# Hand-over of the low-half weight split from the Vector engine to Pool in the first block, and the ordering on `w_lo`

A Trainium2 kernel in raw Bass, reviewed for correctness before it was run.

## The reference

~~~python
import jax
import jax.numpy as jnp
from jax import lax
import numpy as np
D_MODEL = 1024
BATCH = 1
SEQ = 2048
DEPTH = 1
D_MIX = D_MODEL
HG_HEADS = 4
HG_DK = 64
HG_DV = 64
HG_WIDTH = HG_HEADS * HG_DV
HG_CHUNK = 64
POOL_WINDOWS = (2, 4, 8, 16)
POOL_GROUPS = len(POOL_WINDOWS)
POOL_GDIM = 64
POOL_WIDTH = POOL_GROUPS * POOL_GDIM
ATT_HEADS = 8
ATT_KV_HEADS = 2
ATT_HDIM = 64
ATT_WIDTH = ATT_HEADS * ATT_HDIM
WINDOW = 128
ATT_BLOCK = WINDOW
D_FF = 2816
CONV_WIDTH = 3
EPS = 1e-6
IN_COLS = (HG_HEADS * HG_DK, HG_HEADS * HG_DK, HG_WIDTH, HG_WIDTH, POOL_WIDTH,
           ATT_WIDTH, ATT_KV_HEADS * ATT_HDIM, ATT_KV_HEADS * ATT_HDIM)
IN_SPLITS = tuple(int(s) for s in np.cumsum(IN_COLS)[:-1])
D_IN = sum(IN_COLS)
kernel_name = 'hymba_style_hybrid_block'
def rms_norm(x, w):
    xf = x.astype(jnp.float32)
    y = xf * lax.rsqrt(jnp.mean(xf * xf, axis=-1, keepdims=True) + EPS)
    return (y * w.astype(jnp.float32)).astype(x.dtype)
def hgrn2_mixer(q, f_logit, i, gate, lb, norm_w):
    B, S, _ = q.shape
    dt = q.dtype
    f32 = jnp.float32
    qf = jax.nn.silu(q.astype(f32)) * HG_DK ** -0.5
    lb = lb.astype(f32)
    log_f = jnp.logaddexp(jnp.log(lb), jnp.log1p(-lb) + jax.nn.log_sigmoid(f_logit.astype(f32)))
    k = -jnp.expm1(log_f)
    n = S // HG_CHUNK
    def to_chunks(t, d):
        return t.reshape(B, n, HG_CHUNK, HG_HEADS, d).transpose(1, 0, 3, 2, 4)
    qc, kc, gc = to_chunks(qf, HG_DK), to_chunks(k, HG_DK), to_chunks(log_f, HG_DK)
    vc = to_chunks(i.astype(f32), HG_DV)
    causal = jnp.tril(jnp.ones((HG_CHUNK, HG_CHUNK), bool))[:, :, None]
    def step(state, inp):
        q_, k_, v_, g_ = inp
        b = jnp.cumsum(g_, axis=2)
        o_inter = jnp.einsum('bhck,bhkv->bhcv', q_ * jnp.exp(b), state)
        diff = b[:, :, :, None, :] - b[:, :, None, :, :]
        decay = jnp.where(causal, jnp.exp(jnp.where(causal, diff, 0.0)), 0.0)
        scores = jnp.einsum('bhik,bhjk,bhijk->bhij', q_, k_, decay)
        o = o_inter + jnp.einsum('bhij,bhjv->bhiv', scores, v_)
        b_last = b[:, :, -1:, :]
        state = (jnp.exp(b_last[:, :, 0, :])[..., None] * state
                 + jnp.einsum('bhck,bhcv->bhkv', k_ * jnp.exp(b_last - b), v_))
        return state, o
    s0 = jnp.zeros((B, HG_HEADS, HG_DK, HG_DV), f32)
    _, o = lax.scan(step, s0, (qc, kc, vc, gc))
    o = o.transpose(1, 0, 3, 2, 4).reshape(B, S, HG_HEADS, HG_DV)
    o = o * lax.rsqrt(jnp.mean(o * o, axis=-1, keepdims=True) + EPS) * norm_w.astype(f32)
    o = o * jax.nn.silu(gate.astype(f32).reshape(B, S, HG_HEADS, HG_DV))
    return o.reshape(B, S, HG_WIDTH).astype(dt)
def pool_mixer(v, w_grp, scale):
    B, S, _ = v.shape
    f32 = jnp.float32
    vf = v.astype(f32).reshape(B, S, POOL_GROUPS, POOL_GDIM)
    cs = jnp.pad(jnp.cumsum(vf, axis=1), ((0, 0), (1, 0), (0, 0), (0, 0)))
    t = jnp.arange(S)
    pooled = []
    for gi, w in enumerate(POOL_WINDOWS):
        lo = jnp.pad(cs[:, :S - w + 1, gi], ((0, 0), (w - 1, 0), (0, 0)))
        cnt = jnp.minimum(t + 1, w).astype(f32)[None, :, None]
        pooled.append((cs[:, 1:, gi] - lo) / cnt)
    pooled = jnp.stack(pooled, axis=2) - vf
    y = jnp.einsum('bsgc,gcd->bsgd', pooled, w_grp.astype(f32)).reshape(B, S, POOL_WIDTH)
    return (y * scale.astype(f32)).astype(v.dtype)
def sink_swa_attention(q, k, v, sinks):
    B, S, _ = q.shape
    f32 = jnp.float32
    nb = S // ATT_BLOCK
    G = ATT_HEADS // ATT_KV_HEADS
    qb = q.astype(f32).reshape(B, nb, ATT_BLOCK, ATT_KV_HEADS, G, ATT_HDIM)
    def band(t):
        t = t.astype(f32).reshape(B, S, ATT_KV_HEADS, ATT_HDIM)
        t = jnp.pad(t, ((0, 0), (ATT_BLOCK, 0), (0, 0), (0, 0)))
        t = t.reshape(B, nb + 1, ATT_BLOCK, ATT_KV_HEADS, ATT_HDIM)
        return jnp.concatenate([t[:, :-1], t[:, 1:]], axis=2)
    kb, vb = band(k), band(v)
    s = jnp.einsum('bnqhgd,bnkhd->bnhgqk', qb, kb) * ATT_HDIM ** -0.5
    qi = jnp.arange(ATT_BLOCK)[:, None] + ATT_BLOCK
    kj = jnp.arange(2 * ATT_BLOCK)[None, :]
    rel = qi - kj
    in_window = (rel >= 0) & (rel < WINDOW)
    blk = jnp.arange(nb)[:, None, None]
    valid = in_window[None] & ((blk > 0) | (kj[None] >= ATT_BLOCK))
    s = jnp.where(valid[None, :, None, None], s, -jnp.inf)
    sink = sinks.astype(f32).reshape(ATT_KV_HEADS, G)[None, None, :, :, None, None]
    m = jnp.maximum(jnp.max(s, axis=-1, keepdims=True), sink)
    p = jnp.exp(s - m)
    denom = jnp.sum(p, axis=-1, keepdims=True) + jnp.exp(sink - m)
    o = jnp.einsum('bnhgqk,bnkhd->bnqhgd', p / denom, vb)
    return o.reshape(B, S, ATT_WIDTH).astype(q.dtype)
def conv_ffn(h, w_up, conv_w, conv_b, w_down):
    u = h @ w_up
    u = lax.conv_general_dilated(u, conv_w[:, None, :], window_strides=(1,),
                                 padding=[(CONV_WIDTH - 1, 0)],
                                 dimension_numbers=('NWC', 'WIO', 'NWC'),
                                 feature_group_count=2 * D_FF) + conv_b
    gate, val = jnp.split(u, 2, axis=-1)
    return (jax.nn.gelu(gate, approximate=True) * val) @ w_down
def setup_inputs(seed: int = 0) -> dict:
    key = jax.random.key(seed)
    ks = jax.random.split(key, 20)
    def nrm(k, shape, scale):
        return jax.random.normal(k, shape, jnp.float32) * scale
    return {
        'x': nrm(ks[0], (BATCH, SEQ, D_MODEL), 1.0),
        'c': nrm(ks[1], (BATCH, D_MODEL), 1.0),
        'w_ada': nrm(ks[2], (DEPTH, D_MODEL, 6 * D_MODEL), D_MODEL ** -0.5),
        'b_ada': nrm(ks[3], (DEPTH, 6 * D_MODEL), 0.01),
        'g_pre_mix': 1.0 + nrm(ks[4], (DEPTH, D_MODEL), 0.1),
        'g_post_mix': 1.0 + nrm(ks[5], (DEPTH, D_MODEL), 0.1),
        'w_in': nrm(ks[6], (DEPTH, D_MODEL, D_IN), D_MODEL ** -0.5),
        'hg_lb_logits': nrm(ks[7], (DEPTH, HG_HEADS * HG_DK), 1.0),
        'hg_norm': 1.0 + nrm(ks[8], (DEPTH, HG_DV), 0.1),
        'pool_w': nrm(ks[9], (DEPTH, POOL_GROUPS, POOL_GDIM, POOL_GDIM), POOL_GDIM ** -0.5),
        'pool_scale': 1.0 + nrm(ks[10], (DEPTH, POOL_WIDTH), 0.1),
        'attn_sinks': nrm(ks[11], (DEPTH, ATT_HEADS), 1.0),
        'w_out': nrm(ks[12], (DEPTH, D_MIX, D_MODEL), D_MIX ** -0.5),
        'g_pre_ffn': 1.0 + nrm(ks[13], (DEPTH, D_MODEL), 0.1),
        'g_post_ffn': 1.0 + nrm(ks[14], (DEPTH, D_MODEL), 0.1),
        'w_up': nrm(ks[15], (DEPTH, D_MODEL, 2 * D_FF), D_MODEL ** -0.5),
        'conv_w': nrm(ks[16], (DEPTH, CONV_WIDTH, 2 * D_FF), CONV_WIDTH ** -0.5),
        'conv_b': nrm(ks[17], (DEPTH, 2 * D_FF), 0.01),
        'w_down': nrm(ks[18], (DEPTH, D_FF, D_MODEL), D_FF ** -0.5),
    }
def reference(x, c, w_ada, b_ada, g_pre_mix, g_post_mix, w_in, hg_lb_logits, hg_norm,
              pool_w, pool_scale, attn_sinks, w_out, g_pre_ffn, g_post_ffn, w_up,
              conv_w, conv_b, w_down):
    lb_all = jnp.cumsum(jax.nn.softmax(hg_lb_logits.astype(jnp.float32), axis=0), axis=0)
    lb_all = lb_all - lb_all[0:1]
    c_act = jax.nn.silu(c)
    for l in range(DEPTH):
        mod = c_act @ w_ada[l] + b_ada[l]
        sh1, sc1, gt1, sh2, sc2, gt2 = jnp.split(mod[:, None, :], 6, axis=-1)
        h = rms_norm(x, g_pre_mix[l]) * (1.0 + sc1) + sh1
        hq, hf, hi, hgate, pv, aq, ak, av = jnp.split(h @ w_in[l], IN_SPLITS, axis=-1)
        o_a = hgrn2_mixer(hq, hf, hi, hgate, lb_all[l], hg_norm[l])
        o_b = pool_mixer(pv, pool_w[l], pool_scale[l])
        o_c = sink_swa_attention(aq, ak, av, attn_sinks[l])
        mix = jnp.concatenate([o_a, o_b, o_c], axis=-1) @ w_out[l]
        x = x + gt1 * rms_norm(mix, g_post_mix[l])
        h = rms_norm(x, g_pre_ffn[l]) * (1.0 + sc2) + sh2
        y = conv_ffn(h, w_up[l], conv_w[l], conv_b[l], w_down[l])
        x = x + gt2 * rms_norm(y, g_post_ffn[l])
    return x
_drawn_inputs = setup_inputs
def setup_inputs(seed=0):
    import zlib
    import numpy as np
    out = dict(_drawn_inputs(seed))
    spreads = {}
    factors = {'b_ada': 3.644, 'attn_sinks': 8.0, 'conv_b': 8.0}
    for name, (base, spread) in spreads.items():
        noise = np.random.default_rng([zlib.crc32(name.encode()), seed]).standard_normal(out[name].shape)
        drawn = base * np.exp(spread * noise) if base else spread * noise
        out[name] = jnp.asarray(drawn.astype(out[name].dtype))
    for name, factor in factors.items():
        out[name] = (out[name] * factor).astype(out[name].dtype)
    return out
~~~

## The kernel before

This version failed with a semaphore race:

~~~text
SemaphoreRace: Pool (I-847) increments semaphore 121:w_lo from 4 to 5 and is not ordered after SP (I-90)'s wait for it >= 4, which can be met by DVE (I-8201) (incremented it to 3), DVE (I-8203) (incremented it to 4) and also by DVE (I-8201) (incremented it to 3) and this update: on hardware the wait may pass after either.
~~~

Parts that the change does not touch are left out, as marked.

~~~python
import concourse.bass as bass
from concourse import mybir
from contextlib import ExitStack
P = 128
D = 1024
S = 2048
BT = 512
NB = S // BT
TT = BT // P
KD = D // P
DIN = 2048
FF = 2816
NFF = FF // P
FH = (8, 8, 6)
J0 = (0, 8, 16)
HH, HD = 4, 64
CH = 64
NC = BT // CH
AH, AD = 8, 64
WIN = 128
NEG = -3.0e38
EPS = 1e-6
LEVELS = (32, 16, 8, 4, 2, 1)
E_ = 16 + BT
UK = 8
RING = 4
IN_PAIRS = (2, 0, 4, 14, 8, 10, 12, 6)
U_IN, U_OUT = 16, 8
U_UP = tuple(2 * n for n in FH)
OFF_OUT = U_IN
OFF_UP = tuple(U_IN + U_OUT + sum(U_UP[:f]) + KD * f for f in range(3))
OFF_DN = tuple(OFF_UP[f] + U_UP[f] for f in range(3))
UNITS = OFF_DN[2] + KD
OUT_K = ((2, 3), (0, 1), (4, 5), (6, 7))
DN_K = (((0, 1), (2, 3), (4, 5), (6, 7)),) * 2 + (((0, 1), (2,), (3, 4), (5,)),)
E_IN = U_IN
E_DN0 = E_IN + U_UP[0]
E_UP = (E_IN, E_DN0 + 2 * TT, E_DN0 + 2 * TT + U_UP[1])
EVACS = E_UP[2] + U_UP[2]
G_BANKS = (6, 7, 6, 7)
ADA_SETS = 6 * D // 512
ADA_PRE = 4
ADA_AFTER = {2 * i: 4 + i for i in range(8)}
ADA_SLOT = ((0, 1), (2, 3), (4, 5), (6, 7), (0, 1), (2, 3), (8, 0), (1, 2), (3, 8), (0, 1), (8, 0), (1, 0))
ADA_BANK = 3
# ... lines 46 to 48 left out
ACT_STEPS, DVE_STEPS, UP_STEPS, POOL_STEPS = 28, 88, 16, 17
# ... lines 50 to 62 left out
def hymba_block(nc, x, c, w_ada, b_ada, g_pre_mix, g_post_mix, w_in, hg_norm, pool_w, pool_scale,
# ... lines 64 to 66 left out
    ALU = mybir.AluOpType
    ACT = mybir.ActivationFunctionType
    AX = mybir.AxisListType.X
# ... lines 70 to 77 left out
    split_w = nc.dram_tensor("split_w", [UNITS, P, 2, UK * P], fp32, kind="Internal").ap()
    ctx = ExitStack()
    with ctx:
        def sb(name, shape, dt=fp32, at=ctx):
            return at.enter_context(nc.sbuf_tensor(name, shape, dt))
        def sem(name):
            return ctx.enter_context(nc.semaphore(name))
# ... lines 85 to 89 left out
        XT = sb("XT", [P, TT, D])
        T32 = sb("T32", [P, 2, BT])
        G = sb("G", [P, 2, D])
# ... lines 93 to 98 left out
        VT = sb("VT", [P, 91])
        CW = sb("CW", [P, 4, 2 * NFF])
        MOD = sb("MOD", [P, 48])
        AB = sb("AB", [P, 2, 2, KD])
        GC = sb("GC", [P, 2, KD])
        cact = sb("cact", [P, KD])
        CA = sb("CA", [P, KD, 32])
# ... lines 106 to 110 left out
        PW = sb("PW", [P, 2, P])
# ... lines 112 to 119 left out
        KT = sb("KT", [P, 2, WIN + BT])
        VA = sb("VA", [P, TT + 1, P])
        PVc = sb("PVc", [P, 2, 16])
        SS = sb("SS", [P, NC + 1, 2, HD])
        EB = sb("EB", [P, 2, NC])
# ... lines 125 to 127 left out
        XN = sb("XN", [P, TT, D], fp32, nrm)
# ... lines 129 to 132 left out
        GT = mb("GT", [P, TT, 256])
        KDT = mb("KDT", [P, TT, 256])
        O = mb("O", [P, TT, 256])
        R = mb("R", [P, 2, BT])
        fst = ExitStack()
        F = sb("F", [P, 2, BT], fp32, fst)
        fst.close()
        PV = mb("PV", [P, 2, 16 + BT])
        Q = mb("Q", [P, 2, BT])
        K = mb("K", [P, 2, BT])
        B = mb("B", [P, 2, BT])
        A = mb("A", [P, TT, HH, P])
        VH = mb("VH", [P, TT, 256])
        T1 = mb("T1", [P, 2, BT])
        T2 = mb("T2", [P, 2, BT])
        QE = mb("QE", [P, 2, BT])
        AQ = mb("AQ", [P, AH // 2, BT])
        early = ExitStack()
        UT = sb("UT", [P, 3, BT], fp32, early)
        KG = sb("KG", [P, 2, BT], fp32, early)
        ZB = sb("ZB", [P, 2, 2 * BT], fp32, early)
        ZR = sb("ZR", [P, 2, 2 * TT, P], fp32, early)
        early.close()
        late = ExitStack()
        SM = sb("SM", [P, 3, 4, 2 * WIN], fp32, late)
        PT = sb("PT", [P, 2, 2, 4, P], fp32, late)
# ... lines 159 to 163 left out
        XN_ = fb("XN_place", [P, TT, D])
        pTh = fb("pTh", [P, FH[0], BT], f32r)
        pTl = fb("pTl", [P, FH[0], BT], f32r)
        Y = fb("Y", [P, TT, D])
# ... lines 168 to 172 left out
        XN__ = sb("XN_place2", [P, TT, D], fp32, pre)
        sb("PV_place", [P, 2, 16 + BT], fp32, pre)
        AWQK = sb("AWQK", [P, 4, 512], fp32, pre)
# ... lines 176 to 179 left out
        AWT = sb("AWT", [P, 4, 512], fp32, pre)
        pre.close()
        gk = ExitStack()
        AWG = sb("AWG", [P, 4, 512], fp32, gk)
        gk.close()
        quarter = lambda y: y.rearrange("p (k n) -> p k n", n=512)
        AW = (quarter(XT[:, 0:2, :].rearrange("p t d -> p (t d)")), quarter(XT[:, 2:4, :].rearrange("p t d -> p (t d)")),
              quarter(A[:].rearrange("p t h n -> p (t h n)")), AQ[:], quarter(ZB[:].rearrange("p a n -> p (a n)")),
              quarter(ZR[:].rearrange("p a b n -> p (a b n)")), AWQK[:], AWT[:], AWG[:])
        DG = AWQK[:].rearrange("p k (a n) -> p (k a) n", n=P)
        RB = lambda e: G[:, e % 4 // 2, (e % 2) * 512:(e % 2) * 512 + 512]
        ada_bank = lambda e: e if e < ADA_PRE else ADA_BANK
        unit_bank = lambda u, first: u % ADA_BANK if first else u % RING
        ps = ctx.enter_context(nc.psum_tensor("ps", [P, 8, 512], fp32))
        names = """ada0 ada1 ada2 ada3 ada4 ada5 ada6 ada7 ada8 ada_taken ada_col ident_ready params2 mod_read ab_ready next_loaded next_sq next_r raw0 raw1 w_hi w_lo unit_done ada_mm params const_ready stage_tr stage_taken cact_ready dg_ready
          g_mm g_taken x_loaded out_stored prep_r xn_ready prep_tr t32_ready t32_split acc_taken softplus logk k_ready qk_ready
          b_ready q_softplus q_sub q_exp q_ready bexp qe_ready kdd kdexp kd_ready lev_sub lev_exp z_ready level_mm level_taken
# ... lines 197 to 210 left out
        def _(sp):
            def rows(dst, p0, src, n):
                sp.dma_start(stage[p0:p0 + n, dst, :], src.rearrange("l (r q) -> (l r) q", q=P)).then_inc(s["params"], 16)
            rows(0, 82, c, 8)
            rows(0, 0, b_ada, 48)
            rows(0, 48, g_pre_mix, 8)
            rows(0, 56, g_post_mix, 8)
            rows(0, 64, g_pre_ffn, 8)
            rows(0, 72, g_post_ffn, 8)
            rows(0, 80, pool_scale, 2)
            for a in range(2):
                sp.dma_start(stage[90:91, 0, 64 * a:64 * a + 64], hg_norm[:]).then_inc(s["params"], 16)
            def load(slot, src, kt):
                sp.dma_start(raw[:, slot, 0:kt, :], src).then_inc(s[f"raw{slot}"], 16)
            def load_ada(e, h):
                slot, _ = ada_use(e, h)
                sp.dma_start(AW[slot], w_ada_d[:, 4 * h:4 * h + 4, e * 512:e * 512 + 512]).then_inc(s[f"ada{slot}"], 16)
            def load_set(e):
                load_ada(e, 0)
                load_ada(e, 1)
            load_set(0)
            sp.dma_start(XN[:], x_d[0:BT, :].rearrange("(t p) d -> p t d", p=P)).then_inc(s["next_loaded"], 16)
            load_set(1)
            load(0, w_in_d[:, :, IN_PAIRS[0] * P:IN_PAIRS[0] * P + 256], KD)
            load_set(2)
            load_set(3)
            load(1, w_in_d[:, :, IN_PAIRS[1] * P:IN_PAIRS[1] * P + 256], KD)
            sp.dma_start(stage[0:88, 1, :], conv_w[0, 0:2, :].rearrange("t (r q) -> (t r) q", q=P)).then_inc(s["params2"], 16)
            sp.dma_start(stage[0:44, 2, :], conv_w[0, 2:3, :].rearrange("t (r q) -> (t r) q", q=P)).then_inc(s["params2"], 16)
            sp.dma_start(stage[44:88, 2, :], conv_b.rearrange("l (r q) -> (l r) q", q=P)).then_inc(s["params2"], 16)
            sp.dma_start(sink[:], attn_sinks.to_broadcast([P, AH])).then_inc(s["params2"], 16)
            for a in range(2):
                sp.dma_start(PW32[64 * a:64 * a + 64, :, :],
                             pool_w[0, a::2, :, :].rearrange("g c d -> c g d")).then_inc(s["params2"], 16)
            for e in (4, 5):
                sp.wait_ge(s["ada_mm"], e - 3)
                load_set(e)
            sp.sem_inc(s["out_stored"], 64)
            def width(u):
                return place(u)[2] if not place(u)[0] else UK * P
            def keep(u, row=None):
                n = 2 * UK * P if width(u) == UK * P else width(u)
                dst = split_w[u if row is None else row]
                src = wt[:, u % RING, :, :, :].rearrange("p a k n -> p a (k n)").bitcast(fp32)
                if n == 2 * UK * P:
                    sp.dma_start(dst, src).then_inc(s[f"kept{u % RING}"], 16)
                else:
                    sp.dma_start(dst[:, :, 0:n], src[:, :, 0:n]).then_inc(s[f"kept{u % RING}"], 16)
            def rows_of(u, i=None):
                src = split_w[u:u + 1] if i is None else split_w[ds(i * 4 + u, 1)]
                return src.rearrange("u p a n -> p (u a) n")
            def fetch(u, i=None, n=UK * P):
                dst = wt[:, u % RING, :, :, :].rearrange("p a k n -> p a (k n)").bitcast(fp32)
                sp.dma_start(dst[:, :, 0:n], rows_of(u, i)[:, :, 0:n]).then_inc(s[f"pair{u % RING}"], 16)
            def load_x(b):
                sp.wait_ge(s["out_stored"], b * 64 + 64)
                if isinstance(b, int):
                    sp.wait_ge(s["ada_mm"], ADA_SETS)
                sp.dma_start(XT[:], x_d[ds(b * BT, BT), :].rearrange("(t p) d -> p t d", p=P))\
                  .then_inc(s["x_loaded"], 16)
            def load_next(b):
                sp.wait_ge(s["prep_tr"], b * 16 + 16)
                sp.dma_start(XN[:], x_d[ds((b * BT + BT) % S, BT), :].rearrange("(t p) d -> p t d", p=P))\
                  .then_inc(s["next_loaded"], 16)
            def store_out(b):
                for t in range(TT):
                    sp.wait_ge(s["fin_done"], b * 8 + TT + t + 1)
                    sp.dma_start(out_d[ds(b * BT + t * P, P), :], XT[:, t, :]).then_inc(s["out_stored"], 16)
            def first_block():
                def free_raw(q):
                    sp.wait_ge(s["w_lo"], 2 * (q - 1))
                    for u in (2 * q - 4, 2 * q - 3):
                        keep(u)
                def load_pair(q, src):
                    free_raw(q)
                    load(q % 2, src, KD)
                def load_half(q, w, k0, kt, n):
                    free_raw(q)
                    sp.dma_start(raw[:, q % 2, :, :].rearrange("p k n -> p (k n)")[:, 0:kt * 512]
                                 .rearrange("p (k n) -> p k n", n=512), w[:, k0:k0 + kt, n * 512:n * 512 + 512])\
                      .then_inc(s[f"raw{q % 2}"], 16)
                def load_in(q):
                    load_pair(q, w_in_d[:, :, IN_PAIRS[q] * P:IN_PAIRS[q] * P + 256])
                load_in(2)
                load_in(3)
                sp.wait_ge(s["prep_tr"], KD)
                sp.wait_ge(s["ada_mm"], 5)
                load_set(6)
                load_in(4)
                sp.wait_ge(s["ada_mm"], 6)
                load_set(7)
                load_in(5)
                sp.wait_ge(s["ada_mm"], 7)
                load_set(8)
                load_in(6)
                sp.wait_ge(s["ada_mm"], 8)
                load_set(9)
                load_in(7)
                for q in range(U_OUT // 2):
                    if q < 2:
                        sp.wait_ge(s["ada_mm"], 10 + q)
                        load_set(10 + q)
                    load_half(OFF_OUT // 2 + q, w_out_d, 4 * (q % 2), 4, q // 2)
                    if q == 1:
                        load_x(0)
                for f in range(3):
                    for i in range(FH[f] // 2):
                        for v in range(2):
                            col = i * 256 + J0[f] * P + v * FF
                            load_pair(i * 2 + OFF_UP[f] // 2 + v, w_up_d[:, :, col:col + 256])
                    if f == 0:
                        load_next(0)
                    for q in range(KD // 2):
                        load_half(OFF_DN[f] // 2 + q, w_down_d, J0[f] + (q % 2) * FH[f] // 2, FH[f] // 2, q // 2)
                sp.wait_ge(s["w_lo"], UNITS)
                for u in range(UNITS - 4, UNITS):
                    keep(u)
                for v in range(RING):
                    sp.wait_ge(s[f"kept{v}"], 16 * (UNITS // RING))
                for u in range(RING):
                    sp.wait_ge(s["unit_done"], UNITS + u - RING + 1)
                    fetch(u)
                store_out(0)
            def later_block(b, last):
                ub_ = b * UNITS
                def refill(u):
                    sp.wait_ge(s["unit_done"], ub_ + (u - RING + 1))
                    fetch(u, n=width(u))
                for u in range(RING, OFF_OUT + RING):
                    refill(u)
                load_x(b)
                for u in range(OFF_OUT + RING, OFF_UP[0]):
                    refill(u)
                for f in range(3):
                    with sp.Fori(0, FH[f] // 2) as i:
                        for u in range(4):
                            sp.wait_ge(s["unit_done"], ub_ + i * 4 + (OFF_UP[f] + u - RING + 1))
                            fetch(OFF_UP[f] + u, i)
                    if f == 0:
                        load_next(b)
                    for u in range(KD):
                        refill(OFF_DN[f] + u)
                for u in range(RING):
                    sp.wait_ge(s["unit_done"], ub_ + (UNITS + u - RING + 1))
                    fetch(u)
                store_out(b)
            first_block()
            with sp.Fori(1, NB) as b:
                later_block(b, False)
            sp.wait_ge(s["out_stored"], 64 * (NB + 1))
        @block.gpsimd
        def _(pool):
            step = Steps(pool, s["pool_steps"])
            step(pool.memset(ones[:], 1.0))
            step(pool.memset(ident[:], 0.0))
            step(pool.affine_select(out=ident[:], in_=ident[:], compare_op=ALU.not_equal, fill=1.0, base=0,
                                    pattern=[[-1, P]], channel_multiplier=1))
            step(pool.memset(sel[:], 0.0))
            for j in range(4):
                step(pool.memset(sel[32 * j:32 * j + 1, :], 1.0))
            pool.memset(eps[:], EPS).then_inc(s["ident_ready"], 1)
            step(pool.memset(hgmask[:], 0.0))
            for l, w in enumerate(LEVELS):
                v = hgmask[:, l, :].rearrange("p (n w) -> p n w", w=w)
                n = P // (2 * w)
                step(pool.memset(v, 1.0))
                step(pool.affine_select(out=v, in_=v, compare_op=ALU.is_ge, fill=0.0, base=0,
                                        pattern=[[-2 * w, n], [0, w]], channel_multiplier=1))
                step(pool.affine_select(out=v, in_=v, compare_op=ALU.is_ge, fill=0.0, base=w - 1,
                                        pattern=[[2 * w, n], [0, w]], channel_multiplier=-1))
            bands = bmask[:].rearrange("p a h n -> p (a h) n")
            step(pool.memset(bmask[:], 0.0))
            step(pool.affine_select(out=bands, in_=bands, compare_op=ALU.is_ge, fill=NEG, base=-1,
                                    pattern=[[0, 4], [1, 2 * WIN]], channel_multiplier=-1))
            step(pool.affine_select(out=bands, in_=bands, compare_op=ALU.is_ge, fill=NEG, base=WIN,
                                    pattern=[[0, 4], [-1, 2 * WIN]], channel_multiplier=1))
            step(pool.memset(bmask[:, 1, :, 0:WIN], NEG))
            step(pool.memset(identb[:], 0.0))
            step(pool.affine_select(out=identb[:], in_=identb[:], compare_op=ALU.not_equal, fill=1.0, base=0,
                                    pattern=[[-1, P]], channel_multiplier=1))
            step(pool.memset(cmask[:], 1.0))
            step(pool.memset(cmask[:].rearrange("p (n w) -> p n w", w=CH)[:, :, 0:1], 0.0))
            for par in range(2):
                for q in range(2):
                    step(pool.memset(hsel[64 * par:64 * par + 64, q:q + 1], float(par == q)))
            for i, w in enumerate((2, 4, 8, 16)):
                sl = slice(64 * (i % 2), 64 * (i % 2) + 64)
                step(pool.memset(wcol[sl, i // 2:i // 2 + 1], float(w)))
                step(pool.memset(invw[sl, i // 2:i // 2 + 1], 1.0 / w))
            step(pool.iota(corr[:], pattern=[[0, 2], [1, 16]], base=1, channel_multiplier=0,
                           allow_small_or_imprecise_dtypes=True))
            step(pool.memset(halo[:], 0.0))
            step(pool.memset(KT[:, :, 0:WIN], 0.0))
            step(pool.memset(VA[:, 0, :], 0.0))
            step(pool.memset(PVc[:], 0.0))
            step(pool.memset(PW[:], 0.0))
            pool.memset(SS[:, 0, :, :], 0.0).then_inc(s["const_ready"], 1)
            def low(base, u):
                src, hi, lo = split_place(u)
                pool.wait_ge(s["w_hi"], base + (u + 1))
                pool.tensor_tensor(lo, src, hi.bitcast(fp32), ALU.subtract).then_inc(s["w_lo"], 1)
            n_pre = step.n
            def one_block(b, first):
                ub_, eb_ = b * UNITS, b * EVACS
                def refill(base, u):
                    if first:
                        pool.wait_ge(s["unit_done"], base + (u - RING + 1))
                        low(base, u)
                for u in range(RING, OFF_OUT + RING):
                    refill(ub_, u)
                step = Steps(pool, s["pool_steps"], b * POOL_STEPS + n_pre)
                pool.wait_ge(s["acc_taken"], eb_ + 10)
                one = ones[:, 0:32].rearrange("p (a n) -> p a n", a=2)
                step(pool.tensor_tensor(PV[:, :, 0:16], PVc[:], one, ALU.mult))
                pool.wait_ge(s["qe_ready"], b + 1)
                pool.wait_ge(s["level_taken"], b * 13 + 1)
                WA, WB = (y[:].rearrange("p a n -> p (a n)")[:, 0:E_] for y in (O, T1))
                for a in range(2):
                    x_, cur, nxt = PV[:, a, :], WA, WB
                    step(pool.tensor_tensor(cur[:, 1:], x_[:, 1:], x_[:, 0:E_ - 1], ALU.add))
                    for n, w in enumerate((2, 4, 8)[:3 if a else 1]):
                        r = slice(64, 128) if n == 2 * a else slice(0, 128)
                        step(pool.tensor_tensor(nxt[r, 2 * w - 1:], cur[r, 2 * w - 1:], cur[r, w - 1:E_ - w], ALU.add))
                        cur, nxt = nxt, cur
                    for r, y in ((slice(0, 64), nxt), (slice(64, 128), cur)):
                        step(pool.tensor_tensor(y[r, 16:32], y[r, 16:32], corr[r, a, :], ALU.mult))
                        step(pool.tensor_tensor(R[r, a, :], y[r, 16:], invw[r, a:a + 1].to_broadcast([64, BT]), ALU.mult))
                step(pool.tensor_tensor(R[:], R[:], PV[:, :, 16:], ALU.subtract))
                step(pool.tensor_tensor(corr[:], one, one, ALU.mult))
                pool.tensor_tensor(PVc[:], PV[:, :, BT:BT + 16], one, ALU.mult).then_inc(s["pool_ready"], 1)
                assert step.n == POOL_STEPS, step.n
                if first:
                    for u in range(OFF_OUT + RING, OFF_UP[0]):
                        refill(ub_, u)
                    for f in range(3):
                        with pool.Fori(0, FH[f] // 2) as i:
                            for u in range(4):
                                refill(ub_ + i * 4, OFF_UP[f] + u)
                        for u in range(KD):
                            refill(ub_, OFF_DN[f] + u)
            one_block(0, True)
            with pool.Fori(1, NB) as b:
                one_block(b, False)
        @block.tensor
        def _(pe):
            mm, tr = nc.tensor.matmul, nc.tensor.transpose
            def fenced(sem_, value):
                pe.wait_ge(sem_, value)
                pe.sem_inc(s["pe_fence"], 1)
            pe.wait_ge(s["ident_ready"], 1)
            pe.wait_ge(s["params"], 16 * 9)
            tr(ps[:, 1, 0:91], stage[0:91, 0, :], ident[0:91, 0:91]).then_inc(s["stage_tr"], 1)
            def ada_rows(e):
                for h in range(2):
                    slot, use = ada_use(e, h)
                    pe.wait_ge(s[f"ada{slot}"], 16 * use)
                    for j in range(4):
                        ins = mm(ps[32 * j:32 * j + 32, ada_bank(e), :], CA[:, 4 * h + j, :], AW[slot][:, j, :],
                                 start=(h == 0), stop=(h == 1))
                ins.then_inc(s["ada_mm"], 1)
            def ada_columns(e):
                pe.wait_ge(s["ada_taken"], e + 1)
                bank = ada_bank(e)
                for n in range(4):
                    ins = mm(ps[:, bank, n:n + 1], RB(e)[:, n * P:n * P + P], sel[:], start=True, stop=True)
                ins.then_inc(s["ada_col"], 1)
            def prep_tiles(k):
                for t in range(TT):
                    ins = tr(ps[:, 4 + k % 4, t * P:t * P + P], XN[:, t, k * P:k * P + P], ident[:])
                ins.then_inc(s["prep_tr"], 1)
            pe.wait_ge(s["cact_ready"], 1)
            ada_rows(0)
            ada_rows(1)
            ada_columns(0)
            ada_columns(1)
            pe.wait_ge(s["xn_ready"], TT)
            for k in range(4):
                prep_tiles(k)
            ada_rows(2)
            ada_rows(3)
            ada_columns(2)
            ada_columns(3)
            for k in range(4, KD):
                pe.wait_ge(s["t32_ready"], k - 3)
                prep_tiles(k)
                if k == 4:
                    pe.wait_ge(s["params2"], 16 * 6)
                    pe.wait_ge(s["ab_ready"], 1)
                    for i in (1, 2):
                        tr(ps[:, i, 256:344], stage[0:88, i, :], ident[0:88, 0:88]).then_inc(s["stage_tr"], 1)
            def gate_rows(i):
                pe.wait_ge(s["dg_ready"], i + 1)
                mm(ps[:, G_BANKS[i], :], ones[:], DG[:, 4 * i:4 * i + 4, :].rearrange("p a n -> p (a n)"),
                   start=True, stop=True).then_inc(s["g_mm"], 1)
            def one_block(b, first):
                ub_, eb_, tb = b * UNITS, b * EVACS, b * 20 + 8
                def weights(u, i=0):
                    if first:
                        pe.wait_ge(s["w_hi"], i * 4 + (u + 1))
                        pe.wait_ge(s["w_lo"], i * 4 + (u + 1))
                    else:
                        pe.wait_ge(s[f"pair{u % RING}"], (b - 1) * (16 * (UNITS // RING)) + i * 16 + 16 * (u // RING + 1))
                def k_tile(slot, k, bank):
                    w = wh[:, slot, k, :]
                    mm(ps[:, bank, :], w, hTh[:, k, :], start=(k == 0), stop=False)
                    mm(ps[:, bank, :], w, hTl[:, k, :], start=False, stop=False)
                    ins = mm(ps[:, bank, :], wl[:, slot, k, :], hTh[:, k, :], start=False, stop=(k == KD - 1))
                    if k == KD - 1:
                        ins.then_inc(s["unit_done"], 1)
                def product_tm(u, n, ks, ph, hi, lo, first, last, bank_free=None):
                    flat = lambda w, j: w[:, u % RING, :, :].rearrange("p k n -> p (k n)")[:, j * 512:j * 512 + 512]
                    for t in range(TT):
                        if bank_free:
                            pe.wait_ge(s[bank_free[0]], bank_free[1] + t)
                        for j, k in enumerate(ks):
                            h, l = (y[:, k, t * P:t * P + P] for y in (hi, lo))
                            f, e = first and j == 0, last and j == len(ks) - 1
                            mm(ps[:, 4 * n + t, :], h, flat(wh, j), start=f, stop=False)
                            mm(ps[:, 4 * n + t, :], l, flat(wh, j), start=False, stop=False)
                            ins = mm(ps[:, 4 * n + t, :], h, flat(wl, j), start=False, stop=e)
                        if last and t < TT - 1:
                            ins.then_inc(s["tile_done"], 1)
                    ins.then_inc(s["unit_done"], 1)
                def unit(u):
                    weights(u)
                    if first and u >= ADA_BANK:
                        pe.wait_ge(s["acc_taken"], u - ADA_BANK + 1)
                    if not first and u >= RING:
                        pe.wait_ge(s["acc_taken"], eb_ + (u - RING + 1))
                    for k in range(KD):
                        if u == 0:
                            pe.wait_ge(s["t32_split"], tb - 8 + k + 1)
                        k_tile(u % RING, k, unit_bank(u, first))
                    if first:
                        if u - 1 in ADA_AFTER:
                            ada_columns(ADA_AFTER[u - 1])
                        if u in ADA_AFTER:
                            if u:
                                pe.wait_ge(s["mod_read"], ADA_AFTER[u] - ADA_PRE)
                            ada_rows(ADA_AFTER[u])
                def transposed(k, bank, tiles):
                    for t in tiles:
                        ins = tr(ps[:, bank, t * P:t * P + P], XN[:, t, k * P:k * P + P], ident[:])
                    return ins
                def token_major(xs, src, level=0):
                    if level:
                        pe.wait_ge(s["level_taken"], b * 13 + (2 * level + 1))
                    for x_, f in zip(xs, src):
                        pe.wait_ge(s["tok_taken"], b * 7 + (x_ - 1)) if x_ > 1 else None
                        for i in range(4):
                            ins = tr(ps[:, 6 + x_ % 2, i * P:i * P + P], f(i), ident[:])
                        ins.then_inc(s["tok_tr"], 1)
                def two_tiles(buf, a0, g):
                    return lambda i: buf[:, a0 + i % 2, (2 * g + i // 2) * P:(2 * g + i // 2) * P + P]
                def level(o, tok):
                    if o:
                        pe.wait_ge(s["z_ready"], b * 6 + o)
                    else:
                        pe.wait_ge(s["qk_ready"], b + 1)
                    if o >= 2:
                        pe.wait_ge(s["level_taken"], b * 13 + (2 * o - 3))
                    if tok and o % 2:
                        pe.wait_ge(s["tok_taken"], b * 7 + tok)
                    for t in range(TT):
                        for j in range(2):
                            if o:
                                col = (2 * (t % 2) + j) * P
                                ins = mm(ps[:, 4 + 2 * (o % 2) + t // 2, col:col + P],
                                         ZB[:, (o - 1) % 2, j * BT + t * P:j * BT + t * P + P],
                                         ZR[:, (o - 1) % 2, j * TT + t, :], start=True, stop=True)
                            else:
                                col = 4 * t + 2 * j
                                ins = mm(ps[:, 4, col:col + 2], R[:, j, t * P:t * P + P], hsel[:], start=True, stop=True)
                    ins.then_inc(s["level_mm"], 1)
                if first:
                    pe.wait_ge(s["const_ready"], 1)
                    pe.wait_ge(s["ab_ready"], 1)
                    pe.wait_ge(s["stage_taken"], 3)
                for u in range(6):
                    if u < 4:
                        pe.wait_ge(s["y_added"], b * 16 + (u + 1))
                    unit(u)
                pe.wait_ge(s["y_added"], b * 16 + 8)
                pe.wait_ge(s["acc_taken"], eb_ + 6)
                token_major((0, 1), [two_tiles(UT, 0, g) for g in range(2)])
                for u in (6, 7):
                    unit(u)
                level(0, 2)
                pe.wait_ge(s["acc_taken"], eb_ + 8)
                token_major((2,), [lambda i: UT[:, 2, i * P:i * P + P]])
                unit(8)
                unit(9)
                level(1, 3)
                unit(10)
                unit(11)
                level(2, 3)
                unit(12)
                level(3, 3)
                unit(13)
                pe.wait_ge(s["kd_ready"], b + 1)
                token_major((3, 4), [two_tiles(KG, 0, g) for g in range(2)], 3)
                level(4, 3)
                unit(14)
# ... lines 614 to 1136 left out
        def _(dve):
            V = nc.vector
# ... lines 1139 to 1156 left out
            def low_first(u):
                src, hi, lo = split_place(u)
                dve.wait_ge(s["w_hi"], u + 1)
                tt(lo, src, hi.bitcast(fp32), ALU.subtract).then_inc(s["w_lo"], 1)
            low_first(0)
            low_first(1)
# ... lines 1163 to 1444 left out
_INS = ["x", "c", "w_ada", "b_ada", "g_pre_mix", "g_post_mix", "w_in", "hg_norm", "pool_w", "pool_scale", "attn_sinks",
        "w_out", "g_pre_ffn", "g_post_ffn", "w_up", "conv_w", "conv_b", "w_down"]
def kernel(**inputs):
# ... lines 1448 to 1453 left out
    for name in _INS:
        a = _np.ascontiguousarray(inputs[name])
        arrays[f"in_{name}_dram"] = a
        args.append(nc.dram_tensor(f"in_{name}_dram", a.shape, _mybir.dt.from_np(a.dtype), kind="ExternalInput").ap())
    args.append(nc.dram_tensor("out_0_dram", (1, S, D), _mybir.dt.float32, kind="ExternalOutput").ap())
# ... lines 1459 to 1462 left out
~~~

## The change

In the first block each weight unit is split into a high and a low part, and every finished low part is counted on `w_lo`. The Vector engine makes the low parts of the first `RING` units and Pool makes all later ones. The change has Pool hold back until the Vector engine's four units are counted, so that the count is handed over from one engine to the other. Waits for the first four values then refer to the Vector engine's units alone.

~~~diff
--- before.py
+++ after.py
@@ -409,8 +409,9 @@
                 src, hi, lo = split_place(u)
                 pool.wait_ge(s["w_hi"], base + (u + 1))
                 pool.tensor_tensor(lo, src, hi.bitcast(fp32), ALU.subtract).then_inc(s["w_lo"], 1)
             n_pre = step.n
+            pool.wait_ge(s["w_lo"], RING)
             def one_block(b, first):
                 ub_, eb_ = b * UNITS, b * EVACS
                 def refill(base, u):
                     if first:
~~~

## The check

The check is the build for the chip, then a run in the instruction-level simulator with its race detector on. The run must end, and the outputs must be finite and agree with the reference within bounds. The ways it can end:

A. it passes
B. a data race: two accesses to the same memory (SBUF, PSUM or DRAM) that nothing orders, a PSUM bank conflict among them
C. a semaphore race: a wait that different increments can meet, or an increment or clear that is not ordered with a wait and can change what the wait sees
D. deadlock or hang: instructions wait on each other for ever, whether the build finds the cycle, the simulator stops, or the run times out
E. NaN or inf turns up in an output or on the way
F. wrong values: finite, but they differ from the reference by more than the check allows
G. a read of memory that was never written or still holds another tile's data, or an access out of bounds
H. the build refuses the kernel: no space, an operand or instruction that the hardware rules do not allow, or a check of the builder such as low-precision accumulation
I. the chip stops the program with an error

## The review, before the run

**The reported race.** `w_lo` has two incrementers. `low_first(u)` on the Vector engine takes it to 4, and `low(base, u)` on Pool adds the rest.

Before the change, Pool's first increment (u = 4) needed only `unit_done >= 1` and `w_hi >= 5`. Those follow from unit 0 and from the reload of raw slot 0, which needs `w_lo >= 2`. Neither needs the low parts of units 2 and 3. SP's `sp.wait_ge(s["w_lo"], 2 * (q - 1))` at q = 3 could therefore pass on three Vector increments plus one from Pool. `keep(2)` and `keep(3)` could then copy an unfinished low half, and raw slot 1 could be overwritten too early.

**After the change.** `pool.wait_ge(s["w_lo"], RING)` stands in Pool's program before any call of `low`. No Pool increment can precede it, so only the four Vector increments can meet it. Every Pool increment is now ordered after all four.

Waits for 1 to 4 can be met only by the Vector engine, which completes in order. These are PE's `i * 4 + (u + 1)` for units 0–3, SP's 2 and 4, and Pool's new wait for `RING`. Waits for 5 and up need all four Vector increments plus a fixed number of Pool increments, also in order. The same edge covers Pool's later increments 6, 7 and so on.

**Deadlock, the main new risk.** Between `n_pre` and its first `low`, Pool only waits; it signals nothing. `const_ready` and `ident_ready` are raised earlier. The error text shows the Vector engine reaching 4 before Pool's first increment. So the Vector engine reached 4 with no help from the Pool code that is now held back. The new wait cannot close a cycle.

PE's unit 3 needs `w_lo >= 4` and unit 4 needs 5. Pool's low part for unit 4 still waits for `unit_done >= 1`, so its place in the chain is unchanged.

**Counts.** UNITS = 84 + 8 = 92. Pool does u = 4..19 (16), 20..23 (4), then 16 + 8, 16 + 8 and 12 + 8 (68), which is 88. With the Vector engine's 4 that is 92, matching `sp.wait_ge(s["w_lo"], UNITS)`. The wait is outside `one_block` and runs once. Later blocks pass `first=False` and make no low parts.

**Buffers.**
- Raw slots: `free_raw(2)` waits for 2 and `free_raw(3)` for 4, now exactly the consumers of slots 0 and 1. Each low part follows its `w_hi`, so the reader of the high part is covered too.
- Low-half slots: unit 4 reuses slot 0 after `unit_done >= 1`. The DMA of `keep(0)` counts on `kept0`. Its wait on the producer of the high half is in omitted code and untouched.
- `ada` slots: set 6 waits for 5, set 7 for 6, set 8 for 7, set 9 for 8, set 10 for 10 and set 11 for 11. Each covers the last use of its slots. `load_x(0)` waits for all 12 sets before filling `XT`.
- SP order: the reloads up to `load_in(7)` need `unit_done` values up to 8. The sets and pairs needed to reach them are issued earlier.

**Steps, build, numerics.** A bare wait adds nothing to `step.n`, so `n_pre` and the `POOL_STEPS` assertion hold. `RING` is a module constant. No operand, shape, dtype or arithmetic changes, and nothing new is read.

**Least trust.** The omitted Vector and Scalar code deserves the least trust. The earlier run stopped near unit 0 of the first block, so this evidence does not show that what follows is clean. A second fault there, most likely another ordering gap around the early split, would appear now. A matching two-engine fault on `w_hi` is unlikely, since its fifth increment precedes Pool's first low part and raised nothing.

Chances: A 0.81, B 0.05, C 0.06, D 0.03, E 0.01, F 0.02, G 0.01, H 0.005, I 0.005.

Forecast: A.

## The result

The version passed the check. It also gave the right result on a Trainium2 chip.

## Why

**Which wait was open.** SP's waits on `w_lo` come from `sp.wait_ge(s["w_lo"], 2 * (q - 1))`, and the final one asks for `UNITS`. Only q = 3 asks for 4, so the reported SP instruction is `free_raw(3)`. Once it passes, SP runs `keep(2)` and `keep(3)` and then refills raw slot 1.

The error gave two ways to meet it: the two DVE increments to 3 and 4, or the DVE increment to 3 plus Pool's update. In the second case the low part of unit 3 need not exist when SP goes on.

**Why Pool could be early.** Pool's first `low` is for u = 4. It waited only for `unit_done` >= 1 and `w_hi` >= 5. Unit 0 on PE needs `w_lo` >= 1. By `free_raw(2)`, the second load of raw slot 0 needs 2. Neither requires the low parts of units 2 and 3. This also fits the error naming the wait for 4 and not the wait for 2: the load that `load_in(2)` issues stands after the wait for 2 and before the wait for 4.

**What orders it now.** `pool.wait_ge(s["w_lo"], RING)` stands in Pool's program before every call of `low`. Pool's own increments come later on the same engine, so they cannot meet it; the value 4 must come from the Vector engine. Pool's first increment, the fifth in all, therefore follows all four of those.

Pool's update is still not ordered after SP's wait itself. What has gone is the second way to meet that wait. The earlier run failed on this pair, the new one passed, and the printed change is this one line.

**Later values.** A wait for n >= 5, such as PE's `i * 4 + (u + 1)`, needs the four Vector increments and n - 4 of Pool's. That set is fixed. Pool makes 16 + 4 + 16 + 8 + 16 + 8 + 12 + 8 = 88, and 88 + 4 = 92 = `UNITS`, the value SP waits for at the end of the first block.

**No hang.** The last signal before the new wait is `const_ready`. From there to the first increment of `w_lo`, Pool only waits, so the new line holds back only that increment and what follows it. In the error text DVE reaches 4 before Pool's update, so it needed none of these to reach 4, and the passing run ended.

**Small slips, none of them run.**
- `RING - 1` would let Pool act at 3, which is the reported alternative again.
- `RING + 1` would ask for a fifth count. The error shows Pool making that one, and its code stands after the wait; if the Vector engine adds only four, Pool waits for ever.
- The wait placed after the first `refill` loop would come after sixteen Pool increments and order nothing at the hand-over.

**What the evidence does not settle.** The calls of `low_first` for units 2 and 3, and the code that raises `w_hi`, are in lines left out. The four Vector increments are inferred from the error text and the total of 92. Whether the old version ever gave wrong values on a chip is not shown, nor what the extra wait costs in time.

## On a chip

Here the chip run is part of the result: the values were right on a Trainium2 chip, though how often it was run is not shown. A right result alone would not prove the hand-over, since a count met by the wrong increments shows only when the timing is unlucky; the ordering rests on the code and on the simulator's race detector.

## The review in hindsight

The forecast was right. The deciding step was: "No Pool increment can precede it, so only the four Vector increments can meet it." It asked which sets of increments can meet each wait, not whether Pool is ordered after SP, which it still is not.

The hang argument was also sound. It noted that Pool signals nothing between `n_pre` and its first `low`, and took from the error text that the Vector engine reaches 4 without Pool's held-back code.

The remaining doubt was placed on the omitted Vector and Scalar code, and on a second fault that the earlier stop might have hidden. That was a fair reservation, and the passing run closed it. No real flaw shows in the steps that carried the forecast.

## What to carry to other kernels

When two engines increment one semaphore, list for each wait every set of increments that can reach its value; a total that adds up in the end is not enough. For a hand-over, check that the second engine waits for the first one's full count before its own first increment, that the first engine makes no increment after that count, and that the second owes the first no signal which the new wait would hold back. The page "DMA: Bandwidth & Descriptors" of the Trainium skill reports the same arithmetic for two DMAs in flight on one semaphore, where the later one's early counts let a wait for the earlier one pass.
